# A change to a kernel

A Trainium2 kernel in raw Bass. Each change is traced through the code before it is run; then its result is given, and at the end why.

## The inputs

From the reference program:

~~~python
D_MODEL = 1024
BATCH = 1
SEQ = 512
DEPTH = 2
GRID_W = 64
CTX_LEN = 256
HEAD_DIM = 64
N_HEADS_TOTAL = D_MODEL // HEAD_DIM
A_HEADS = N_HEADS_TOTAL // 2
A_KV_HEADS = A_HEADS // 4
A_REP = A_HEADS // A_KV_HEADS
B_HEADS = N_HEADS_TOTAL // 4
C_HEADS = N_HEADS_TOTAL // 4
DIFF_DIM = HEAD_DIM // 2
WIN_H_MAX = 8
WIN_W = 16
Q_BLOCK = 128
FFN_DIM = ((8 * D_MODEL // 3 + 127) // 128) * 128
ROPE_THETA = 10000.0
EPS = 1e-6
IN_SIZES = (A_HEADS * HEAD_DIM, A_KV_HEADS * HEAD_DIM, A_KV_HEADS * HEAD_DIM,
            B_HEADS * HEAD_DIM, B_HEADS * HEAD_DIM, B_HEADS * HEAD_DIM,
            C_HEADS * HEAD_DIM, C_HEADS * HEAD_DIM, C_HEADS * HEAD_DIM)
IN_COLS = A_HEADS * HEAD_DIM + 2 * A_KV_HEADS * HEAD_DIM + 3 * B_HEADS * HEAD_DIM + 3 * C_HEADS * HEAD_DIM
CHUNK = 64
QBLOCK = 128
MIX_WIDTH = D_MODEL
CONV_WIDTH = MIX_WIDTH // 4
CONV_K = 3
ATT_WIDTH = (MIX_WIDTH - CONV_WIDTH) // 2
DSA_HEADS = ATT_WIDTH // HEAD_DIM
ROPE_DIM = HEAD_DIM // 4
def setup_inputs(seed=0):
    out = dict(first_inputs(seed))
    for name, value in second_inputs(seed + 1).items():
        if name != "x":
            out[name + "_2"] = value
    return out
def setup_inputs(seed=0):
    import zlib
    import numpy as np
    out = dict(_drawn_inputs(seed))
    spreads = {}
    factors = {'b_ada': 3.048,
     'g_norm1': 8.0,
     'gq_a': 8.0,
     'gk_a': 8.0,
     'gq_b': 8.0,
     'gk_b': 8.0,
     'rpb_b': 8.0,
     'gq_c': 8.0,
     'gk_c': 8.0,
     'lambda_q1': 8.0,
     'lambda_k1': 8.0,
     'lambda_q2': 8.0,
     'lambda_k2': 6.825,
     'g_subln': 21.672,
     'g_norm2': 8.0,
     'conv_b': 8.0,
     'rel_bias_2': 3.241}
    for name, (base, spread) in spreads.items():
        noise = np.random.default_rng([zlib.crc32(name.encode()), seed]).standard_normal(out[name].shape)
        drawn = base * np.exp(spread * noise) if base else spread * noise
        out[name] = __import__('jax').numpy.asarray(drawn.astype(out[name].dtype))
    for name, factor in factors.items():
        out[name] = (out[name] * factor).astype(out[name].dtype)
    return out
~~~

## The kernel

This version passes the check below. Parts that the changes do not touch are left out, as marked.

~~~python
import math
from contextlib import ExitStack
import numpy as np
import concourse.bass as bass
from concourse import mybir
F32 = mybir.dt.float32
F32R = mybir.dt.float32r
I32 = mybir.dt.int32
ALU = mybir.AluOpType
ACT = mybir.ActivationFunctionType
AX = mybir.AxisListType
P = 128
D = 1024
KT = D // P
SEQ = 512
CTX = 256
MEM = 256
DEPTH = 2
GRID_W = 64
# ... lines 20 to 23 left out
FT = FFN // P
# ... lines 25 to 33 left out
NRAW = 3
NSPLIT = 3
# ... lines 36 to 38 left out
    half = dim // 2
    inv = (10000.0 ** (-np.arange(0, half, 2, dtype=np.float32) / half)).astype(np.float32)
    t = np.arange(SEQ)
    row, col = (t // GRID_W).astype(np.float32), (t % GRID_W).astype(np.float32)
# ... lines 43 to 45 left out
def constant_arrays():
    i = np.arange(P)
    eye = (i[:, None] == i[None, :]).astype(np.float32)
    mean = np.full((P, P), 1.0 / D, np.float32)
    blk64 = (i[:, None] // 64 == i[None, :] // 64).astype(np.float32)
    blk32 = (i[:, None] // 32 == i[None, :] // 32).astype(np.float32)
    pair = np.zeros((P, P), np.float32)
    pair[i[::2] + 1, i[::2]] = -1.0
    pair[i[::2], i[::2] + 1] = 1.0
    half_d = np.zeros((P, P), np.float32)
    freq = np.zeros((P, 2), np.float32)
    half_i = np.zeros((P, P), np.float32)
    for mat, period, half, c in ((half_d, 64, 8, 0), (half_i, 32, 4, 1)):
# ... lines 59 to 64 left out
    q = np.arange(P) % 64
    start = np.clip(q - WIN_W // 2, 0, GRID_W - WIN_W)
    kc = np.arange(GRID_W)
# ... lines 68 to 74 stand in the diff
def param_columns():
# ... lines 76 to 83 left out
PCOL, NPARAM = param_columns()
NGRP = -(-NPARAM // P)
GAINS = ("gq_a", "gk_a", "gq_b", "gk_b", "gq_c", "gk_c", "g_subln")
# ... lines 87 to 115 left out
            add(("mix_in", l), "w_in_2", l, 0, KT, tile["pieces"])
# ... lines 117 to 124 left out
        for step in ffn_steps(GROUPS_2, 1):
# ... lines 126 to 132 left out
ADA_FIRST = 4
# ... lines 134 to 144 left out
TOKENS = {"x": SEQ, "c": CTX}
# ... lines 146 to 179 left out
    before = [m for m in range(j) if m % 2 == j % 2 and ("blk" in tiles[m] or is_value(tiles[m]))]
# ... lines 181 to 194 left out
INDEX_FIRST, CONV_STEP = 5, 17
# ... lines 196 to 203 left out
def build(nc, A, out, counts):
# ... lines 205 to 210 left out
    def mark(name, key, by=1):
        totals[name] = totals.get(name, 0) + by
        assert (name, key) not in marked, (name, key)
        marked.add((name, key))
        counts[name, key] = totals[name]
        return sems[name], by
    def at(name, key):
        if strict:
            return sems[name], counts[name, key]
        return sems[name], counts.get((name, key), 1)
    marked = set()
    strict = bool(counts)
    with ctx:
        def sb(name, shape, dt=F32, where=ctx):
            return where.enter_context(nc.sbuf_tensor(name, shape, dt))
        XT = sb("x_t", [P, KT, SEQ])
        CT = sb("ctx_t", [P, KT, CTX])
        HH = sb("h_hi", [P, KT, SEQ], F32R)
        HL = sb("h_lo", [P, KT, SEQ], F32R)
        RAW = sb("w_raw", [P, NRAW, KT, P])
        WH = sb("w_hi", [P, NSPLIT, KT, P], F32R)
        WL = sb("w_lo", [P, NSPLIT, KT, P], F32R)
# ... lines 233 to 239 stand in the diff
        SILU = sb("silu_c", [P, KT, 2])
        SILUS = sb("silu_split", [P, KT, 4], F32R)
        SEL = sb("sum_split", [4, 2])
        HG = sb("head_gain", [P, 2, len(GAINS)])
        LAM = sb("lam", [P, 2, 4])
        RELC = sb("rel_const", [P, 12])
# ... lines 246 to 252 left out
        IW = sb("idx_weights", [P, 4, 8])
# ... lines 254 to 269 stand in the diff
        def prm_range(name, i, n):
            c = PCOL[name][0] + i
            return PRM[:, :, :].rearrange("p g c -> p (g c)")[:, c:c + n]
        ph = ExitStack()
        XN = sb("x_nat", [P, 6, D], where=ph)
        PROWS = sb("param_rows", [P, NGRP, P], where=ph)
        RPBR, RELR = RSTD[0:120, 0:P], RSTD[0:12, P:SEQ]
        WA = sb("w_ada_first", [P, 4, KT, 4 * P], where=ph)
# ... lines 278 to 280 left out
        QK = sb("qk_t", [P, 13, SEQ + CTX], where=ph)
# ... lines 282 to 285 left out
        AROW = sb("ada_rows", [4, 4 * P], where=ph)
# ... lines 287 to 297 left out
        TBK = sb("rel_bias_t", [P, 6, 256], where=ph)
        DMASK = sb("sel_mask", [P, 4, SEQ], where=ph)
# ... lines 300 to 314 left out
        ph = ExitStack()
# ... lines 316 to 328 stand in the diff
                     "rot_done", "rope_step", "scores_done", "bias_step", "neg_max", "exp_done", "mix_step", "sum_recip", "recip_turned", "recip_copied",
# ... lines 330 to 351 left out
        def wide(slot):
# ... lines 353 to 363 stand in the diff
                            sp.dma_start(to, view).then_inc(*mark("rows_in", (name, a), 16))
                for i, name in enumerate(("lambda_q1", "lambda_k1", "lambda_q2", "lambda_k2")):
                    for l in range(DEPTH):
                        sp.dma_start(LAMV[:, l, i, :], A[name][l:l + 1, :].broadcast_to([P, 32])).then_inc(
# ... lines 368 to 376 stand in the diff
                        sp.wait_ge(*at("first_lo", 4 * ADA_FIRST - 1))
                    else:
                        sp.wait_ge(*at("h_hi", (("n1", "c", l), 0)))
                if n < 4:
                    sp.dma_start(ROPE[:, n, :], A["const_rope"][:, n, :]).then_inc(*mark("rope_in", (l, n), 16))
                    return
                if (l, n) == (0, 4):
                    sp.wait_ge(*at("pad_written", "rpb"))
                part, h = (n - 4) // B_HEADS, (n - 4) % B_HEADS
                row = (l * B_HEADS + h) * 15 + 1 - part
                sp.dma_start(TB[64 * part:64 * part + 64, h, :, :],
                             bass.AP(RPB_PAD.tensor, row * 64 * P + 63, [[P - 1, 64], [64 * P, 14], [1, 64]])).then_inc(
                                 *mark("tab_in", ("win", l) if n == 11 else (l, n), 16))
# ... lines 390 to 408 stand in the diff
                    src = pieces[0][2]
                    w = A[name][layer, :, src:src + P]
                    for half in range(2):
                        sp.dma_start(RAW[64 * half:64 * half + 64, c % NRAW, 0:4, :],
                                     w[256 * half:256 * half + 256, :].rearrange("(k p) n -> p k n", p=64)).then_inc(
# ... lines 414 to 417 left out
                if name == "w_ada":
                    src = pieces[0][2]
# ... lines 420 to 431 left out
        def tok(S):
            return TOK[:, RMS.index(S), 0:TOKENS[S[1]] // P]
        LN_MEAN, LN_VAR, LN_STD, LN_SHIFT = (TOK[:, len(RMS) + i, :] for i in range(4))
        def rms_bank(S):
# ... lines 436 to 443 stand in the diff
            return S[0] in ("ln2", "ln3") and k % 4 != 3
# ... lines 445 to 601 left out
        def _(pool):
# ... lines 603 to 607 left out
            for c, (name, _, _, nk, _) in enumerate(CHUNKS):
                if c in norms:
                    S = norms[c]
                    for k in range(KT):
                        if lo_on_pool(S, k):
                            pool.wait_ge(*at("h_hi", (S, k)))
                            nc.gpsimd.tensor_tensor(HL[:, k, :], XT[:, k, :], HH[:, k, :].bitcast(F32),
# ... lines 615 to 623 stand in the diff
            def stage_end():
# ... lines 625 to 635 left out
            def weights(c):
                w = (WH[:, c % NSPLIT], WL[:, c % NSPLIT])
                pe.wait_ge(*at("w_lo", c))
                return w
            def tile_t(c, out_ap, acts, T, nk=KT, normed=None):
                w = weights(c)
# ... lines 642 to 653 stand in the diff
                                             IDENT)
# ... lines 655 to 661 stand in the diff
                for t in range(column.shape[1]):
                    m = pe.matmul(PS[:, bank, t * P:(t + 1) * P], column[:, t:t + 1].broadcast_to([P, P]), IDENT, start=True,
                                  stop=True)
# ... lines 665 to 677 stand in the diff
                    pe.wait_ge(*at("v_copied" if is_value(tiles[p]) else "blk_std", (S, p)))
            def turn_values(S, j, T):
                for t in range(T // P):
                    m = pe.transpose(PS[:, 4 + j % 2, t * P:(t + 1) * P], SQ[j % 2][:, t * P:(t + 1) * P], IDENT)
                m.then_inc(*mark("v_turned", (S, j)))
            def ada_product(out_ap, hi, lo, j):
                for k in range(2):
                    for n, w in enumerate((hi, lo)):
                        m = pe.matmul(out_ap, SILUS[:, 2 * j + k, :], w[:, k, :], start=(j == 0 and k == 0 and n == 0),
                                      stop=(j == 3 and k == 1 and n == 1))
                return m
# ... lines 689 to 697 left out
            def ada_turn(rows, out):
                for n in range(4):
                    m = pe.matmul(out(n), rows[:, n * P:(n + 1) * P], SEL[:, :], start=True, stop=True)
                return m
# ... lines 702 to 858 left out
            def layer_norm(S, mem_tiles=None):
# ... lines 860 to 865 left out
                tok_sum(RSTD, 4, b + 3, 4).then_inc(*mark("stat_done", S))
# ... lines 867 to 870 left out
                pe.wait_ge(*at("tok_mean", S))
# ... lines 872 to 910 stand in the diff
                    attend(attention_plan_1(s, l))
                    stage_end()
                    out_proj(("out", s, l), IDS["out", s, l], TOKENS[s])
                    rms_stat(("n2", s, l))
# ... lines 915 to 921 stand in the diff
                        before_last=turn_mem if l == DEPTH - 1 else None)
                    if l + 1 < DEPTH:
                        rms_stat(("n1", s, l + 1))
# ... lines 925 to 930 stand in the diff
                            pe.wait_ge(*at("rope_step", (("mix_in", l), 2, "sum")))
                            pe.wait_ge(*at("v_copied", (("mix_in", l), 3)))
# ... lines 933 to 938 left out
                project(("mix_in", l), mixer_tiles(), IDS["mix_in", l], SEQ, {0: HALF_D, 2: HALF_I},
                        ("ln3", l - 1) if l else None, logits)
# ... lines 941 to 979 left out
        def _(act):
# ... lines 981 to 985 left out
            def split(c):
                nk = KT if CHUNKS[c][0] == "w_ada" else CHUNKS[c][3]
                act.wait_ge(*at(f"w_loaded{c % NRAW}", c))
                if c >= NSPLIT:
                    act.wait_ge(*at("w_used", c - NSPLIT))
                nc.scalar.activation(WH[:, c % NSPLIT, 0:nk, :], RAW[:, c % NRAW, 0:nk, :], ACT.Copy).then_inc(
                    *mark("w_hi", c))
# ... lines 993 to 1006 stand in the diff
                warmed.append(n)
                nc.scalar.activation(WARM[:, n:n + 1], EPSC[:, 0:1], ACT.Sqrt)
            def square(S, tile, k, ready):
                act.wait_ge(*ready)
                if k >= 4:
                    act.wait_ge(*at("sum_step", (S, max(k - 4, 1))))
                nc.scalar.activation(SQ4[k % 4][:, 0:tile.shape[1]], tile, ACT.Square).then_inc(*mark("sq_ready", (S, k)))
            def rms_std(S):
                act.wait_ge(*at("stat_done", S))
                nc.scalar.activation(tok(S), rms_sums(S), ACT.Sqrt, bias=EPSC[:, 0:1]).then_inc(
                    *mark("tok_std", S))
# ... lines 1018 to 1034 left out
                                act.wait_ge(*at("v_turned" if is_value(tiles[p]) else "blk_done", (S, p)))
# ... lines 1036 to 1196 left out
            def layer_norm(S, cs=None, evict=None):
# ... lines 1198 to 1205 left out
                for k in range(KT):
# ... lines 1207 to 1210 left out
                    nc.scalar.activation(XT[:, k, :], XT[:, k, :], ACT.Identity, bias=prm(name + "_b_2", S[1] * KT + k),
                                         scale=prm(name + "_g_2", S[1] * KT + k)).then_inc(*mark("x_ready", (S, k)))
                    if S != ("ln3", DEPTH - 1):
                        act.wait_ge(*at("x_ready", (S, k)))
                        nc.scalar.activation(HH[:, k, :], XT[:, k, :], ACT.Copy).then_inc(*mark("h_hi", (S, k)))
            act.dma_start(PACK[:, :], A["const_pack"]).then_inc(*mark("consts_in", "pack", 16))
            act.wait_ge(*at("zeroed", "prows"))
            pieces = [piece for name in FIRST_ROWS for piece in row_pieces(name)]
            for n, (a, to, view) in enumerate(pieces):
# ... lines 1220 to 1269 stand in the diff
                    out_proj(("out", s, l), IDS["out", s, l], TOKENS[s], XT if s == "x" else CT, rms=("n2", s, l))
# ... lines 1271 to 1281 left out
            for l in range(DEPTH):
                if l == 0:
                    act.dma_start(POSI[:, :], A["positions_2"][0:1, :].broadcast_to([P, SEQ])).then_inc(
                        *mark("tab_in", ("pos", l), 16))
# ... lines 1286 to 1293 stand in the diff
                        nc.scalar.activation(ROPE2[:, i, :], ROPE2[:, i, :], ACT.Sin).then_inc(*mark("trig_act", (l, i)))
# ... lines 1295 to 1306 left out
                project(("mix_in", l), mixer_tiles(), IDS["mix_in", l], SEQ, QK2, 0, beside)
# ... lines 1308 to 1348 left out
        def _(dve):
# ... lines 1350 to 1354 left out
            def own(name, key, ins):
                ins.then_inc(*mark(name, key))
                dve.wait_ge(*at(name, key))
            def lo(name, key, out_ap, full, hi):
                nc.vector.tensor_tensor(out_ap, full, hi.bitcast(F32), ALU.subtract).then_inc(*mark(name, key))
            def add_square(S, k, T, total):
                if k == 0:
                    return
                for m in ((0, 1) if k == 1 else (k,)):
                    dve.wait_ge(*at("sq_ready", (S, m)))
                own("sum_step", (S, "total" if k == KT - 1 else k), nc.vector.tensor_tensor(
                    total[:, 0:T], SQ4[0][:, 0:T] if k == 1 else total[:, 0:T], SQ4[k % 4][:, 0:T], ALU.add))
# ... lines 1367 to 1379 stand in the diff
                for k in range(KT + 1):
# ... lines 1381 to 1420 left out
                        own("rope_step", (S, j, "cos"), nc.vector.tensor_tensor(q, q, tables[:, t["rope"], 0:T], ALU.mult))
                        nc.vector.tensor_tensor(q, q, r, ALU.add).then_inc(*mark("rope_step", (S, j, "sum")))
# ... lines 1423 to 1455 left out
                own("sum_step", ((ln, "mean"), "total" if k == KT - 1 else k), nc.vector.tensor_tensor(
                    ACC[:, :], x[:, 0, :] if k == 1 else ACC[:, :], x[:, k, :], ALU.add))
                if k == KT - 1:
                    add_square((ln, "var"), k, T, RSTD)
            def out_proj(S, cs, T, x, gate, rms=None, ln=None):
                for n in range(KT):
                    residual(S, n, cs[n], PS[:, lin_bank(n), 0:T], n, T, x, gate(n), ALPHA)
                    beside_residual(S, n, n, T, x, rms, ln)
            def attend(att):
                S, steps, turns, groups, PTt = att["S"], att["steps"], att["turns"], att["groups"], att["PT"]
# ... lines 1466 to 1471 stand in the diff
                            ps = scores(att, i, lane)
# ... lines 1473 to 1483 left out
                                    own("bias_step", (S, i, lane, n), nc.vector.tensor_tensor_reduce(
                                        ps[:, a:b], ps[:, a:b], bias, 1.0, TAKEN, ALU.add, ALU.max, BMAX[:, c:c + 1]))
# ... lines 1486 to 1648 left out
            nc.vector.tensor_copy(PRM[:, 0, :], PS[:, 6, 0:P]).then_inc(*mark("param_step", "first_rows"))
            nc.vector.tensor_copy(PRM[:, PCOL["c"][0] // P, c0:c0 + 16], PS[:, 6, P + c0:P + c0 + 16]).then_inc(
                *mark("turned_taken", "first_rows"))
            dve.wait_ge(*at("consts_in", "pack"))
            own("param_step", "sel", nc.vector.tensor_tensor(SEL[:, :], IDENT[0:4, 0:2], IDENT[0:4, 2:4], ALU.add))
            def late_params():
# ... lines 1655 to 1663 stand in the diff
                for l in range(DEPTH):
                    v = LAMV[:, l, :, :].rearrange("p (a b) d -> p a b d", b=2)
                    own("param_step", ("lam_prod", l),
                        nc.vector.tensor_tensor(prod[:, l], v[:, :, 0, :], v[:, :, 1, :], ALU.mult))
                    nc.vector.tensor_reduce(LAM[:, l, 2:4], prod[:, l], AX.X, ALU.add).then_inc(
                        *mark("param_step", "lam_sum" if l else ("lam_sum", l)))
            def lam_ends():
                dve.wait_ge(*at("param_act", "lam_exp"))
                for l in range(DEPTH):
                    lam_init = 0.8 - 0.6 * math.exp(-0.3 * l)
                    own("param_step", ("lam_diff", l), nc.vector.tensor_tensor(LAM[:, l, 3:4], LAM[:, l, 1:2],
                                                                              LAM[:, l, 0:1], ALU.subtract))
                    own("param_step", ("neg_lam", l), nc.vector.tensor_scalar(LAM[:, l, 2:3], LAM[:, l, 3:4], -lam_init,
                                                                             None, ALU.add))
                    nc.vector.tensor_scalar(HG[:, l, 6:7], prm("gains", l * len(GAINS) + 6), 1.0 - lam_init, None,
                                            ALU.mult).then_inc(*mark("param_step", ("g_sub", l)))
# ... lines 1680 to 1683 left out
            def gain_mod(l, a, b):
                for w, name in enumerate(("g_norm1", "g_norm2")):
                    if not a <= 8 + 24 * w < b:
                        continue
                    for s in range(2):
# ... lines 1689 to 1716 stand in the diff
                                                    ALU.add).then_inc(*mark("bias_step", ("window", l, h)))
                        dve.wait_ge(*at("rope_in", (l, 3)))
# ... lines 1719 to 1723 left out
                for s in streams(l):
# ... lines 1725 to 1731 left out
                    out_proj(("out", s, l), IDS["out", s, l], TOKENS[s], CT if si else XT,
# ... lines 1733 to 1739 stand in the diff
                    norm(("n2", s, l), x, TOKENS[s], lambda k: GMOD[:, l, 1, si, k:k + 1],
                         lambda k: MOD[:, l, 24 + k, si:si + 1])
                    ffn(("ffn", s, l), IDS["ffn", s, l], TOKENS[s], l, GROUPS_1, 2, x,
                        lambda k: MOD[:, l, 40 + k, si:si + 1], rms=("n1", s, l + 1) if l + 1 < DEPTH else None,
                        first="x" if l == DEPTH - 1 else None, before_last=turn_mem if l == DEPTH - 1 else None)
                    stage_end()
            for l in range(DEPTH):
# ... lines 1747 to 1774 left out
                def beside(step):
# ... lines 1776 to 1781 left out
                    for n in index_logits(step):
# ... lines 1783 to 1792 left out
                        if h == 7:
                            last = DMASK[:, t, t * P:nk]
                            own("idx_step", (l, t, "causal"), nc.vector.tensor_tensor(last, last, CAUSAL, ALU.add))
                    if index_rounds(step) is not None:
# ... lines 1797 to 1800 left out
                            own("idx_step", (l, t, r, "out"), nc.vector.match_replace(sc, TOP8[:, :], sc, TAKEN))
# ... lines 1802 to 1814 stand in the diff
                    own("trig_step", (l, "float"), nc.vector.tensor_copy(TMP[0], POSI[:, :]))
                    angles((2, 3))
                project(("mix_in", l), mixer_tiles(), IDS["mix_in", l], SEQ, QK2, 0, ROPE2,
                        lambda t: DV[:, :, :] if t["kind"] == "dv" else VN2[:, :, t["col"]:t["col"] + P], beside)
# ... lines 1819 to 1864 left out
~~~

## The check

Each version is built for the chip and then run in the instruction-level simulator with its race detector on. The run must end, and the outputs must be finite and agree with the reference within bounds. A version can fail by a data race, a semaphore race, a deadlock, NaN or inf, wrong values, a read of memory that it has not written, or a refusal by the build. The simulator fills memory that was never written with NaN and refuses most reads of bytes that still belong to an earlier tile.

## Change 1, to the kernel above

~~~diff
--- before.py
+++ after.py
@@ -68,7 +68,8 @@
     inside = (kc[None, :] >= start[:, None]) & (kc[None, :] < start[:, None] + WIN_W)
     window = np.where(inside, 0.0, NEG).astype(np.float32)
     causal = np.where(i[None, :] // CHUNK <= i[:, None] // CHUNK, 0.0, NEG).astype(np.float32)
-    pack = np.concatenate([eye, mean, blk64, blk32, pair, half_d, half_i, causal, window, freq], axis=1)
+    head = np.tile(np.array([0.125, 1.0, 0.125, 1.0, 32.0 ** -0.5, 1.0], np.float32), (P, 1))
+    pack = np.concatenate([eye, eye[::-1], blk64, blk32, pair, half_d, half_i, causal, window, freq, head, mean[:, :1]], axis=1)
     ca, sa = axial_tables(64)
     cc, sc = axial_tables(32)
     return {"const_pack": pack, "const_rope": np.stack([ca, sa, cc, sc], axis=1)}
@@ -233,7 +234,7 @@
         ACC = sb("acc", [P, SEQ])
         RSTD = sb("rstd", [P, SEQ])
         WORK = sb("work", [P, 4 * 768])
-        PACK = sb("const_sb", [P, 8 * P + 64 + 2])
+        PACK = sb("const_sb", [P, 8 * P + 64 + 2 + 6 + 1])
         PRM = sb("params", [P, NGRP, P])
         MOD = sb("mod", [P, DEPTH, 48, 2])
         GMOD = sb("gain_mod", [P, DEPTH, 2, 2, KT])
@@ -254,16 +255,18 @@
         TOK = sb("tok_stats", [P, 11, 4])
         WARM = sb("table_warm", [P, 16])
         PS = ctx.enter_context(nc.psum_tensor("psum", [P, 8, 512], F32))
-        IDENT, MEAN, BLK64, BLK32, PAIR, HALF_D, HALF_I, CAUSAL = (PACK[:, i * P:(i + 1) * P] for i in range(8))
+        IDENT, FLIP, BLK64, BLK32, PAIR, HALF_D, HALF_I, CAUSAL = (PACK[:, i * P:(i + 1) * P] for i in range(8))
         WINDOW = PACK[:, 8 * P:8 * P + 64]
         FREQ = PACK[:, 8 * P + 64:8 * P + 66]
+        HEAD_SCALE = PACK[:, 8 * P + 66:8 * P + 72]
+        MEAN = PACK[:, 8 * P + 72:8 * P + 73]
         BLK = (BLK64, BLK32)
         SQ = [WORK[:, 512 * i:512 * i + 512] for i in range(2)]
         TMP = [WORK[:, 1024 + 512 * i:1536 + 512 * i] for i in range(2)]
         SQ4 = SQ + TMP
         MEMN = WORK[:, 0:2 * D].rearrange("p (i c) -> p i c", i=2)
         PROBS = {width: [WORK[:, width * i:width * (i + 1)] for i in range(4 * 768 // width)] for width in (512, 768)}
-        TMP_ROWS = [WORK[0:4, 512 * b:512 * b + 512] for b in range(ADA_FIRST)]
+        FIRST_ROW = WORK[0:4, 2048 + 3 * P:2048 + 7 * P]
         def prm(name, i):
             c = PCOL[name][0] + i
             return PRM[:, c // P, c % P:c % P + 1]
@@ -316,13 +319,13 @@
         OUTS = sb("out_nat", [P, 4, D], where=ph)
         ph.close()
         RPB_PAD = nc.dram_tensor("rpb_pad", (120, 64, P), F32).ap()
-        REL_PAD = nc.dram_tensor("rel_pad", (12, P, 384), F32).ap()
+        REL_PAD = nc.dram_tensor("rel_pad", (12, 384), F32).ap()
         for i in range(NRAW):
             sem(f"w_loaded{i}")
         for i in range(4):
             sem(f"ada_in{i}")
         for name in ("w_hi", "w_lo", "w_used", "stage_end", "consts_in", "lam_in", "rows_in", "first_rows_in", "x_in", "ctx_in", "mem_in",
-                     "bias_in", "rel_in", "rope_in", "tab_in", "bias2_in", "pad_written", "rel_written", "sq_summed", "zeroed", "x_ready", "ada_ready", "first_hi", "first_lo", "first_used", "ada_rows", "ada_turned", "ada_taken", "v_turned", "mem_hi_made", "mem_lo_made", "turned", "turned_taken", "param_step", "param_act",
+                     "bias_in", "rel_in", "rope_in", "tab_in", "bias2_in", "pad_written", "rel_written", "rel_flipped", "zeroed", "x_ready", "first_turned", "first_hi", "first_lo", "first_used", "ada_rows", "ada_turned", "ada_taken", "v_turned", "mem_hi_made", "mem_lo_made", "turned", "turned_taken", "param_step", "param_act",
                      "ada_done", "sq_ready", "sum_step", "stat_done", "tok_step", "tok_var", "tok_std", "tok_rstd", "tok_mean", "rstd_spread", "mean_spread",
                      "shift_done", "shifted", "norm_step", "norm_mid", "h_hi", "h_lo", "h_lo_pool",
                      "lin_done", "raw_copied", "raw_squared", "v_copied", "blk_done", "blk_std", "qk_step",
@@ -353,11 +356,21 @@
             return slot.rearrange("p k c -> p (k c)").rearrange("p (k n) -> p k n", n=4 * P)
         @block.sync
         def _(sp):
+            def gain_rows():
+                for l in range(DEPTH):
+                    for i, name in enumerate(GAINS):
+                        c = PCOL["gains"][0] + l * len(GAINS) + i
+                        w = A[name].shape[1]
+                        to = PROWS[c % P:c % P + 1, c // P, :].rearrange("p (r w) -> p r w", w=w)
+                        sp.dma_start(to, A[name][l:l + 1, :].unsqueeze(1).broadcast_to([1, P // w, w])).then_inc(
+                            *mark("rows_in", (name, l), 16))
             for i in range(4):
+                if i == 3:
+                    sp.wait_ge(*at("turned", "first_rows"))
+                    gain_rows()
                 w = A["w_ada"][0, :, i * 4 * P:(i + 1) * 4 * P].rearrange("(k p) n -> p k n", p=P)
                 sp.dma_start(WA[:, i, :, :], w).then_inc(*mark(f"ada_in{i}", "first", 16))
             def rest_of_rows():
-                sp.wait_ge(*at("turned", "first_rows"))
                 for name in PCOL:
                     if name not in FIRST_ROWS + ("gains",):
                         for a, to, view in row_pieces(name):
@@ -368,9 +381,7 @@
                             *mark("lam_in", "last" if (i, l) == (3, DEPTH - 1) else (name, l), 16))
                 sp.dma_start(RELC[:, :], bass.AP(A["rel_reversed"].tensor, 0, [[0, P], [REL_SIZE, 12]]),
                              allow_slow_non_contiguous=True).then_inc(*mark("rows_in", "rel_const", 16))
-                sp.wait_ge(*at("bias_in", "rpb"))
-                sp.dma_start(RPB_PAD, RPBR[:, :].unsqueeze(1).broadcast_to([120, 64, P])).then_inc(
-                    *mark("pad_written", "rpb", 16))
+            rest_of_rows()
             def table(l, n):
                 if n == 0:
                     if l == 0:
@@ -390,19 +401,15 @@
             tables = {IDS["qkv", "c", l][0] + TABLE_LAG + n: (l, n) for l in range(DEPTH) for n in range(12)}
             rel = IDS["ffn", "x", 0]
             for c, (name, layer, k0, nk, pieces) in enumerate(CHUNKS):
-                if c == NRAW:
-                    rest_of_rows()
                 if c - 1 in tables:
                     table(*tables[c - 1])
                 if c == rel[6]:
                     sp.wait_ge(*at("zeroed", "rows"))
                     sp.dma_start(RELR[:, 127:127 + REL_SIZE], A["rel_reversed"].rearrange("l h r -> (l h) r")).then_inc(
                         *mark("rel_in", "last", 16))
-                if c in rel[20:24]:
-                    n = 3 * (c - rel[20])
+                if c == rel[20]:
                     sp.wait_ge(*at("zeroed", "rel"))
-                    sp.dma_start(REL_PAD[n:n + 3], RELR[n:n + 3, :].unsqueeze(1).broadcast_to([3, P, 384])).then_inc(
-                        *mark("rel_written", "last" if n == 9 else n, 16))
+                    sp.dma_start(REL_PAD[:, :], RELR[:, :]).then_inc(*mark("rel_written", "last", 16))
                 if c >= NRAW:
                     sp.wait_ge(*at("w_lo", c - NRAW))
                 if name == "w_out":
@@ -436,8 +443,11 @@
             return 2 if S[0] == "n1" else 6
         def rms_sums(S):
             if S[0] == "n1" and S[2] == 0:
-                return PS[:, 0:TOKENS[S[1]] // P, 8 * int(S[1] == "c")]
+                return PS[:, int(S[1] == "c"), 0:TOKENS[S[1]] // P]
             return PS[:, rms_bank(S), 0:TOKENS[S[1]] // P]
+        FIRST_TURNS = (3, 3, 3, 3, 4, 5)
+        def first_squares(n):
+            return [(("n1", "xc"[m // KT], 0), m % KT) for m in (2 * n - 12, 2 * n - 11) if 0 <= m < 2 * KT]
         def ln_bank(S):
             return 0 if S[0] == "ln3" else 4
         def lo_on_pool(S, k):
@@ -615,9 +625,11 @@
                                                     ALU.subtract).then_inc(*mark("h_lo_pool", (S, k)))
                 nk = KT if name == "w_ada" else nk
                 pool.wait_ge(*at("w_hi", c))
-                nc.gpsimd.tensor_tensor(WL[:, c % NSPLIT, 0:nk, :], RAW[:, c % NRAW, 0:nk, :],
-                                        WH[:, c % NSPLIT, 0:nk, :].bitcast(F32), ALU.subtract).then_inc(
-                                            *mark("w_lo", c))
+                step = 2 if name in ("w_in", "w_in_2") else nk
+                for k in range(0, nk, step):
+                    m = nc.gpsimd.tensor_tensor(WL[:, c % NSPLIT, k:k + step, :], RAW[:, c % NRAW, k:k + step, :],
+                                                WH[:, c % NSPLIT, k:k + step, :].bitcast(F32), ALU.subtract)
+                m.then_inc(*mark("w_lo", c))
         @block.tensor
         def _(pe):
             stage = [0]
@@ -642,12 +654,12 @@
                 product(out_ap, lambda a, k: w[a][:, k, :], lambda b, k: acts[b][:, k, 0:T], nk, normed).then_inc(
                     *mark("w_used", c))
             H = (HH, HL)
-            def turn_in(S, n):
-                for i in range(n):
+            def turn_in(S, ns):
+                for i in ns:
                     for half in range(2):
-                        b = (2 * i + half) % 8
-                        if 2 * i + half >= 8:
-                            pe.wait_ge(*at("turned_taken", (S, 2 * i + half - 8)))
+                        b = (2 * i + half) % 4
+                        if 2 * i + half >= 4:
+                            pe.wait_ge(*at("turned_taken", (S, 2 * i + half - 4)))
                         rows = MEMN if S == "mem" else XN
                         for k in range(4):
                             m = pe.transpose(PS[:, b, k * P:(k + 1) * P], rows[:, i, (4 * half + k) * P:(4 * half + k + 1) * P],
@@ -655,7 +667,7 @@
                         m.then_inc(*mark("turned", (S, 2 * i + half)))
             def tok_sum(sums, n, bank, col):
                 for t in range(n):
-                    m = pe.matmul(PS[:, bank, col + t:col + t + 1], sums[:, t * P:(t + 1) * P], MEAN[:, 0:1], start=True,
+                    m = pe.matmul(PS[:, bank, col + t:col + t + 1], sums[:, t * P:(t + 1) * P], MEAN, start=True,
                                   stop=True)
                 return m
             def tok_rows(bank, column):
@@ -665,13 +677,17 @@
                 return m
             def rms_stat(S):
                 pe.wait_ge(*at("sum_step", (S, "total")))
-                tok_sum(ACC, TOKENS[S[1]] // P, rms_bank(S), 0).then_inc(*mark("stat_done", S))
+                bank = rms_bank(S)
+                if S[0] == "n1" and S[2] == 0:
+                    bank = int(S[1] == "c")
+                    pe.wait_ge(*at("turned_taken", ("in", 11)))
+                tok_sum(ACC, TOKENS[S[1]] // P, bank, 0).then_inc(*mark("stat_done", S))
             def spread(S):
                 pe.wait_ge(*at("tok_rstd", S))
                 tok_rows(7, tok(S)).then_inc(*mark("rstd_spread", S))
             def ln_shift(ln, S):
                 pe.wait_ge(*at("resid", (S, 0 if ln[0] != "ln3" else KT * (len(GROUPS_2) - 1))))
-                pe.matmul(PS[:, ln_bank(ln) + 2, :], MEAN, XT[:, 0, :], start=True, stop=True).then_inc(*mark("shift_done", ln))
+                pe.matmul(PS[:, ln_bank(ln) + 2, :], MEAN.broadcast_to([P, P]), XT[:, 0, :], start=True, stop=True).then_inc(*mark("shift_done", ln))
             def aux_bank_free(S, tiles, j):
                 p = aux_before(tiles, j)
                 if p is not None:
@@ -872,39 +888,40 @@
                 tok_rows(b + 1, LN_SHIFT).then_inc(*mark("mean_spread", S))
                 if mem_tiles is not None:
                     mem_tiles([2, 3])
+            def first_turn(b):
+                pe.wait_ge(*at("ada_rows", (0, b)))
+                ada_turn(FIRST_ROW, lambda n: PS[:, 4, 8 * b + 2 * n:8 * b + 2 * n + 2]).then_inc(*mark("first_turned", b))
             pe.wait_ge(*at("consts_in", "pack"))
             pe.wait_ge(*at("first_rows_in", "last"))
             pe.wait_ge(*at("zeroed", "prows"))
             pe.transpose(PS[:, 6, 0:P], PROWS[:, 0, :], IDENT)
             pe.transpose(PS[:, 6, P:2 * P], PROWS[:, PCOL["c"][0] // P, :], IDENT).then_inc(*mark("turned", "first_rows"))
-            pe.wait_ge(*at("x_in", "last"))
-            pe.wait_ge(*at("ctx_in", "last"))
             pe.wait_ge(*at("turned_taken", "first_rows"))
-            turn_in("in", 6)
-            pe.wait_ge(*at("turned_taken", ("in", 11)))
             pe.wait_ge(*at("param_step", "silu_lo"))
             for n in range(4 * ADA_FIRST):
                 pe.wait_ge(*at("first_lo", n))
-                ada_product(PS[0:4, 4 + n // 4, :], wide(WH[:, n % NSPLIT]), wide(WL[:, n % NSPLIT]), n % 4).then_inc(
-                    *mark("first_used", n))
-                S, k = ("n1", "xc"[n // KT], 0), n % KT
-                pe.wait_ge(*at("sq_ready", (S, k)))
-                for t in range(TOKENS[S[1]] // P):
-                    m = pe.matmul(PS[:, t, 8 * (n // KT):8 * (n // KT) + 1], SQ4[k % 4][:, t * P:(t + 1) * P], MEAN[:, 0:1], start=k == 0,
-                                  stop=k == KT - 1)
-                m.then_inc(*(mark("stat_done", S) if k == KT - 1 else mark("sq_summed", (S, k))))
-            for b in range(ADA_FIRST):
-                pe.wait_ge(*at("ada_rows", (0, b)))
-                m = ada_turn(TMP_ROWS[b], lambda n: PS[:, 4, 8 * b + 2 * n:8 * b + 2 * n + 2])
-            m.then_inc(*mark("ada_ready", "first"))
-            pe.wait_ge(*at("rows_in", "rel_const"))
-            pe.wait_ge(*at("first_rows_in", "gains"))
-            for g in range(1, NGRP):
-                m = pe.transpose(PS[:, 5, (g - 1) * P:g * P], PROWS[:, g, :], IDENT)
-            m.then_inc(*mark("turned", "params"))
+                r = (n + 2) % NSPLIT
+                ada_product(PS[0:4, 4 + n // 4, :], wide(WH[:, r]), wide(WL[:, r]), n % 4).then_inc(*mark("first_used", n))
+                for i, after in enumerate(FIRST_TURNS):
+                    if after == n:
+                        pe.wait_ge(*(at("x_in", 3) if i < 4 else at("ctx_in", 5)))
+                        turn_in("in", [i])
+                for S, k in first_squares(n - 1):
+                    if k == KT - 1:
+                        rms_stat(S)
+                if n % 4 == 1 and n > 4:
+                    first_turn(n // 4 - 1)
+            first_turn(ADA_FIRST - 1)
+            def late_params():
+                pe.wait_ge(*at("rows_in", "rel_const"))
+                for g in range(1, NGRP):
+                    m = pe.transpose(PS[:, 5, (g - 1) * P:g * P], PROWS[:, g, :], IDENT)
+                m.then_inc(*mark("turned", "params"))
             for l in range(DEPTH):
                 for s in ("c", "x"):
                     spread(("n1", s, l))
+                    if (s, l) == ("c", 0):
+                        late_params()
                     project(("qkv", s, l), qkv_tiles(s, l), IDS["qkv", s, l], TOKENS[s], {0: PAIR, 2: PAIR}, ("n1", s, l))
                     stage_end()
                 for s in streams(l):
@@ -915,7 +932,7 @@
                     stage_end()
                 def turn_mem():
                     pe.wait_ge(*at("mem_in", "last"))
-                    turn_in("mem", 2)
+                    turn_in("mem", range(2))
                 for s in streams(l):
                     spread(("n2", s, l))
                     ffn(("ffn", s, l), IDS["ffn", s, l], TOKENS[s], GROUPS_1, 2, ("n2", s, l),
@@ -925,6 +942,15 @@
                     stage_end()
             for l in range(DEPTH):
                 def logits(step):
+                    if CONV_STEP - 4 <= step < CONV_STEP - 1:
+                        pair = step - CONV_STEP + 4
+                        if pair == 0:
+                            pe.wait_ge(*at("bias2_in", (l, 5)))
+                            pe.wait_ge(*at("rope_step", (("mix_in", l), 7, "sin")))
+                        if pair == 2:
+                            pe.wait_ge(*at("bias_step", ("rel", l, 0)))
+                        pe.matmul(PS[:, 6 + pair % 2, :], FLIP, TBK[:, 2 * pair:2 * pair + 2, :], start=True, stop=True).then_inc(
+                            *mark("rel_flipped", (l, pair)))
                     for n in index_logits(step):
                         t, h = INDEX_STEPS[n]
                         if n == 0:
@@ -993,14 +1019,6 @@
             def split_ahead(c):
                 if c + AHEAD < len(CHUNKS):
                     split(c + AHEAD)
-            def gain_rows():
-                for l in range(DEPTH):
-                    for i, name in enumerate(GAINS):
-                        c = PCOL["gains"][0] + l * len(GAINS) + i
-                        w = A[name].shape[1]
-                        to = PROWS[c % P:c % P + 1, c // P, :].rearrange("p (r w) -> p r w", w=w)
-                        act.dma_start(to, A[name][l:l + 1, :].unsqueeze(1).broadcast_to([1, P // w, w])).then_inc(
-                            *mark("first_rows_in", "gains" if (l, i) == (DEPTH - 1, len(GAINS) - 1) else (name, l), 16))
             warmed = []
             def warm_sqrt():
                 n = len(warmed)
@@ -1220,50 +1238,55 @@
                 act.dma_start(to, view).then_inc(*mark("first_rows_in", "last" if n == len(pieces) - 1 else a, 16))
             for i in range(6):
                 src = A["x"][0, i * P:(i + 1) * P, :] if i < 4 else A["ctx"][0, (i - 4) * P:(i - 3) * P, :]
-                act.dma_start(XN[:, i, :], src).then_inc(*mark("x_in" if i < 4 else "ctx_in", "last" if i in (3, 5) else i, 16))
+                act.dma_start(XN[:, i, :], src).then_inc(*mark("x_in" if i < 4 else "ctx_in", i, 16))
             act.wait_ge(*at("zeroed", "rpb"))
             act.dma_start(RPBR[:, 48:79], A["rpb_b"].rearrange("l h a b -> (l h a) b")).then_inc(*mark("bias_in", "rpb", 16))
-            act.wait_ge(*at("turned", "first_rows"))
-            gain_rows()
             act.wait_ge(*at("turned_taken", "first_rows"))
             c0 = PCOL["c"][0] % P
             silu_in = PRM[:, PCOL["c"][0] // P, c0:c0 + 16].rearrange("p (s k) -> p k s", s=2)
             nc.scalar.activation(SILU[:, :, :], silu_in, ACT.Silu).then_inc(*mark("param_act", "silu"))
             act.wait_ge(*at("param_act", "silu"))
             nc.scalar.activation(SILUS[:, :, 0:2], SILU[:, :, :], ACT.Copy).then_inc(*mark("param_act", "silu_hi"))
+            def first_row(b):
+                act.wait_ge(*at("first_used", 4 * b + 3))
+                if b:
+                    act.wait_ge(*at("first_turned", b - 1))
+                nc.scalar.activation(FIRST_ROW, PS[0:4, 4 + b, :], ACT.Copy).then_inc(*mark("ada_rows", (0, b)))
             for n in range(4 * ADA_FIRST):
-                S, k = ("n1", "xc"[n // KT], 0), n % KT
-                if k == 0:
-                    act.wait_ge(*at("turned_taken", ("in", 11 if n else 7)))
-                if n >= 4:
-                    before = ("n1", "xc"[(n - 4) // KT], 0)
-                    act.wait_ge(*(at("stat_done", before) if (n - 4) % KT == KT - 1 else
-                                  at("sq_summed", (before, (n - 4) % KT))))
-                T = TOKENS[S[1]]
-                nc.scalar.activation(SQ4[k % 4][:, 0:T], (XT, CT)[n // KT][:, k, 0:T], ACT.Square).then_inc(
-                    *mark("sq_ready", (S, k)))
                 if n % 4 == 0:
                     act.wait_ge(*at(f"ada_in{n // 4}", "first"))
                 if n >= NSPLIT:
                     act.wait_ge(*at("first_used", n - NSPLIT))
-                nc.scalar.activation(wide(WH[:, n % NSPLIT]), WA[:, n // 4, n % 4 * 2:n % 4 * 2 + 2, :], ACT.Copy).then_inc(
+                nc.scalar.activation(wide(WH[:, (n + 2) % NSPLIT]), WA[:, n // 4, n % 4 * 2:n % 4 * 2 + 2, :], ACT.Copy).then_inc(
                     *mark("first_hi", n))
-            act.wait_ge(*at("stat_done", ("n1", "c", 0)))
-            for b in range(ADA_FIRST):
-                act.wait_ge(*at("first_used", 4 * b + 3))
-                nc.scalar.activation(TMP_ROWS[b], PS[0:4, 4 + b, :], ACT.Copy).then_inc(*mark("ada_rows", (0, b)))
-            rms_std(("n1", "c", 0))
-            rms_std(("n1", "x", 0))
+                if n == 4:
+                    act.wait_ge(*at("bias_in", "rpb"))
+                    act.dma_start(RPB_PAD, RPBR[:, :].unsqueeze(1).broadcast_to([120, 64, P])).then_inc(
+                        *mark("pad_written", "rpb", 16))
+                for S, k in first_squares(n):
+                    if S[1] == "c" and k < 4:
+                        m = KT - 4 + k
+                        act.wait_ge(*at("sum_step", (("n1", "x", 0), m if m < KT - 1 else "total")))
+                    T = TOKENS[S[1]]
+                    square(S, (XT if S[1] == "x" else CT)[:, k, 0:T], k, at("turned_taken", ("in", 7 if S[1] == "x" else 11)))
+                if n % 4 == 1 and n > 4:
+                    first_row(n // 4 - 1)
+                if n == 4 * ADA_FIRST - 2:
+                    rms_std(("n1", "x", 0))
+                    rms_std(("n1", "c", 0))
             for c in range(AHEAD):
+                act.wait_ge(*at("first_used", 4 * ADA_FIRST - NSPLIT + c))
                 split(c)
-            act.wait_ge(*at("param_step", "lam_sum"))
-            nc.scalar.activation(LAM[:, :, 0:2], LAM[:, :, 2:4], ACT.Exp).then_inc(*mark("param_act", "lam_exp"))
+            first_row(ADA_FIRST - 1)
             for l in range(DEPTH):
                 for s in ("c", "x"):
                     T, x = TOKENS[s], XT if s == "x" else CT
                     norm(("n1", s, l), T, lambda k: MOD[:, l, k, int(s == "c"):int(s == "c") + 1])
                     project(("qkv", s, l), qkv_tiles(s, l), IDS["qkv", s, l], TOKENS[s], QK, SEQ if s == "c" else 0)
                     stage_end()
+                if l == 0:
+                    act.wait_ge(*at("param_step", "lam_sum"))
+                    nc.scalar.activation(LAM[:, :, 0:2], LAM[:, :, 2:4], ACT.Exp).then_inc(*mark("param_act", "lam_exp"))
                 for s in streams(l):
                     attend(attention_plan_1(s, l))
                     stage_end()
@@ -1286,8 +1309,7 @@
                 if l == 0:
                     act.wait_ge(*at("rel_written", "last"))
                 for h in range(6):
-                    act.dma_start(TBK[:, h, :], bass.AP(REL_PAD.tensor, (l * 6 + h) * P * 384 + 127, [[383, P], [1, 256]])
-                                  ).then_inc(*mark("bias2_in", (l, h), 16))
+                    act.dma_start(TBK[:, h, :], bass.AP(REL_PAD.tensor, (l * 6 + h) * 384, [[1, P], [1, 256]])).then_inc(*mark("bias2_in", (l, h), 16))
                 def sines(tables):
                     for i in tables:
                         act.wait_ge(*at("trig_step", (l, i, "max")))
@@ -1367,13 +1389,13 @@
             def rms_rstd(S):
                 dve.wait_ge(*at("tok_std", S))
                 nc.vector.reciprocal(tok(S), tok(S)).then_inc(*mark("tok_rstd", S))
-            def turn_in(S, n, dst):
-                for i in range(n):
+            def turn_in(S, ns, dst):
+                for i in ns:
                     for half in range(2):
                         dve.wait_ge(*at("turned", (S, 2 * i + half)))
                         d, t = dst(i)
                         nc.vector.tensor_copy(d[:, 4 * half:4 * half + 4, t * P:(t + 1) * P],
-                                              PS[:, (2 * i + half) % 8, :].rearrange("p (k c) -> p k c", c=P)).then_inc(
+                                              PS[:, (2 * i + half) % 4, :].rearrange("p (k c) -> p k c", c=P)).then_inc(
                                                   *mark("turned_taken", (S, 2 * i + half)))
             def norm(S, src, T, gain, bias):
                 dve.wait_ge(*at("rstd_spread", S))
@@ -1466,6 +1488,8 @@
                 prob = att["prob"]
                 w = att["nt"] * P
                 for i in range(len(steps) + 5):
+                    if S == ("att", "x", 0) and i == 2:
+                        lam_ends()
                     if i < len(steps):
                         st = steps[i]
                         for lane in range(2):
@@ -1655,9 +1679,9 @@
                 dve.wait_ge(*at("turned", "params"))
                 own("param_step", "prm", nc.vector.tensor_copy(PRM[:, 1:NGRP, :], PS[:, 5, 0:(NGRP - 1) * P].rearrange(
                     "p (g c) -> p g c", c=P)))
-                for i, scale in enumerate((0.125, 1.0, 0.125, 1.0, 32.0 ** -0.5, 1.0)):
-                    src = prm_range("gains", 0, 2 * len(GAINS)).rearrange("p (l i) -> p l i", i=len(GAINS))[:, :, i]
-                    nc.vector.tensor_scalar(HG[:, :, i], src, scale, None, ALU.mult).then_inc(*mark("param_step", ("hg", i)))
+                src = prm_range("gains", 0, 2 * len(GAINS)).rearrange("p (l i) -> p l i", i=len(GAINS))[:, :, 0:6]
+                nc.vector.tensor_tensor(HG[:, :, 0:6], src, HEAD_SCALE.unsqueeze(1).broadcast_to([P, 2, 6]),
+                                        ALU.mult).then_inc(*mark("param_step", "hg"))
             def lam_sums():
                 prod = WORK[:, 2048 + 2 * P:2048 + 3 * P].rearrange("p (l a d) -> p l a d", l=2, a=2)
                 dve.wait_ge(*at("lam_in", "last"))
@@ -1689,28 +1713,34 @@
                         nc.vector.scalar_tensor_tensor(GMOD[:, l, w, s, :], MOD[:, l, 8 + 24 * w:16 + 24 * w, s], 1.0,
                                                        prm_range(name, l * KT, KT), ALU.add, ALU.mult).then_inc(
                                                            *mark("param_step", ("gmod", l, w, s)))
-            turn_in("in", 6, lambda i: (XT, i) if i < 4 else (CT, i - 4))
             dve.wait_ge(*at("param_act", "silu_hi"))
             lo("param_step", "silu_lo", SILUS[:, :, 2:4], SILU[:, :, :], SILUS[:, :, 0:2])
             for n in range(4 * ADA_FIRST):
                 dve.wait_ge(*at("first_hi", n))
-                lo("first_lo", n, wide(WL[:, n % NSPLIT]), WA[:, n // 4, n % 4 * 2:n % 4 * 2 + 2, :], wide(WH[:, n % NSPLIT]))
-            lam_sums()
-            dve.wait_ge(*at("ada_ready", "first"))
+                r = (n + 2) % NSPLIT
+                lo("first_lo", n, wide(WL[:, r]), WA[:, n // 4, n % 4 * 2:n % 4 * 2 + 2, :], wide(WH[:, r]))
+                for i, after in enumerate(FIRST_TURNS):
+                    if after == n:
+                        turn_in("in", [i], lambda i: (XT, i) if i < 4 else (CT, i - 4))
+                for S, k in first_squares(n):
+                    if S[1] == "c" and k == 1:
+                        dve.wait_ge(*at("stat_done", ("n1", "x", 0)))
+                    add_square(S, k, TOKENS[S[1]], ACC)
+            rms_rstd(("n1", "x", 0))
+            rms_rstd(("n1", "c", 0))
+            dve.wait_ge(*at("first_turned", ADA_FIRST - 1))
             own("param_step", ("mod", 0), take_mod(0, 0, 4 * ADA_FIRST, PS[:, 4, 0:8 * ADA_FIRST]))
             gain_mod(0, 0, 4 * ADA_FIRST)
-            late_params()
-            rms_rstd(("n1", "c", 0))
-            rms_rstd(("n1", "x", 0))
             for l in range(DEPTH):
                 for s in ("c", "x"):
                     si = int(s == "c")
                     x = CT if si else XT
                     norm(("n1", s, l), x, TOKENS[s], lambda k: GMOD[:, l, 0, si, k:k + 1],
                          lambda k: MOD[:, l, k, si:si + 1])
+                    if (s, l) == ("c", 0):
+                        late_params()
+                        lam_sums()
                     if not si:
-                        if l == 0:
-                            lam_ends()
                         dve.wait_ge(*at("tab_in", ("win", l)))
                         for h in range(B_HEADS):
                             nc.vector.tensor_tensor(TB[:, h], TB[:, h], WINDOW.unsqueeze(1).broadcast_to([P, 14, 64]),
@@ -1733,7 +1763,7 @@
                              lambda k: MOD[:, l, 16 + k, si:si + 1], rms=("n2", s, l))
                     stage_end()
                 def turn_mem():
-                    turn_in("mem", 2, lambda i: (CT, i))
+                    turn_in("mem", range(2), lambda i: (CT, i))
                 for s in streams(l):
                     si = int(s == "c")
                     x = CT if si else XT
@@ -1802,13 +1832,18 @@
                         if r == TOPK // 8 - 1:
                             own("idx_step", (l, t, "mask"), nc.vector.tensor_scalar(sc, sc, TAKEN / 2, NEG, ALU.is_gt,
                                                                                    ALU.mult))
+                    if CONV_STEP - 3 <= step < CONV_STEP:
+                        pair = step - CONV_STEP + 3
+                        ps = PS[:, 6 + pair % 2, :].rearrange("p (h c) -> p h c", h=2)
+                        dve.wait_ge(*at("rel_flipped", (l, pair)))
+                        nc.vector.tensor_copy(TBK[:, 2 * pair:2 * pair + 2, 0:P], ps[:, :, 0:P]).then_inc(
+                            *mark("bias_step", ("rel_low", l, pair)))
+                        nc.vector.tensor_tensor(TBK[:, 2 * pair:2 * pair + 2, P:2 * P], ps[:, :, P:2 * P],
+                                                CAUSAL.unsqueeze(1).broadcast_to([P, 2, P]), ALU.add).then_inc(
+                                                    *mark("bias_step", ("rel", l, pair)))
                     if step == CONV_STEP:
                         short_conv()
                     if step == CONV_STEP + 2:
-                        dve.wait_ge(*at("bias2_in", (l, 5)))
-                        for h in range(6):
-                            nc.vector.tensor_tensor(TBK[:, h, P:2 * P], TBK[:, h, P:2 * P], CAUSAL, ALU.add).then_inc(
-                                *mark("bias_step", ("causal", l, h)))
                         nc.vector.tensor_copy(DMASK[:, 0, 0:P], CAUSAL).then_inc(*mark("bias_step", ("first", l)))
                 if l == 0:
                     dve.wait_ge(*at("tab_in", ("pos", l)))
~~~

### Trace

1. The hunks in order.
 - Constants: the pack gains FLIP, six head scales and one mean column. PACK becomes 8*128+64+2+6+1 = 1097 wide.
 - FIRST_ROW replaces TMP_ROWS. REL_PAD shrinks to (12, 384).
 - Semaphores: `sq_summed` and `ada_ready` go; `rel_flipped` and `first_turned` come.
 - SP: gain rows move here, rest_of_rows comes earlier, the RPB_PAD write leaves, REL_PAD becomes one DMA.
 - First rms sums use banks 0 and 1. Pool splits its subtract for w_in.
 - PE: turns use banks 0..3 inside the first loop, first_turn is per block, late_params (bank 5) moves after the first spread, and flip matmuls use banks 6/7.
 - ACT: first loop rewritten, with split waits and a later lam_exp.
 - DVE: loop rewritten, late_params and lam_sums moved after the first norm, lam_ends moved into attend, flips taken.

2. Pack. The parts are 8 blocks of 128, then 64, 2, 6, 1, which match the slices 1024, 1088, 1090, 1096. MEAN is [P,1]; `MEAN.broadcast_to([P, P])` is the same stationary form as `column[:, t:t + 1].broadcast_to([P, P])`. Every element is 1/D as before. Closed.

3. Row loads. Does `rows_in` at "rel_const" cover the gains? The gains are marked at i == 3 and rel_const is last in rest_of_rows, so its count is the full total. PROWS writes follow `sp.wait_ge(*at("turned", "first_rows"))`, and PE reached that after `zeroed`. `x_in` at 3 and `ctx_in` at 5 are also full totals.

4. First loop, split slots. n=0 uses slot 2, n=1 slot 0, n=15 slot 2. ACT waits first_used n-3 before refilling, and DVE's WL write follows first_hi n. The last three, 13, 14, 15, sit in slots 0, 1, 2, and `first_used, 4 * ADA_FIRST - NSPLIT + c` gives 13+c for chunk c in slot c. ACT's first_row(3) also waits first_used 15. Closed.

5. First loop, cycles. At n=3 DVE issues first_lo 3 and takes turns 0..7; PE does product 3 and then those turns, each waiting for the half four earlier. At n=5 PE takes context tile 5 and then waits ada_rows 0, which ACT writes after first_hi 5 and first_used 3. No cycle appears.
 Squares: n=6 gives x k=0,1; n=9 gives x 6,7; n=13 gives c 6,7. DVE reaches x total at n=9, and PE sums it at n=10 after product 10. DVE waits stat_done x at n=10 after issuing first_lo 10, so PE can get there. At n=14 ACT waits both stats after first_hi 14, and PE sums c after product 14. SQ4 reuse by c k=0..3 waits x sums 4, 5, 6, total. Closed.

6. FIRST_ROW is WORK 2432..2944; SQ4 ends at 2048 and prod is 2304..2432, so they are disjoint. ACT rewrites it only after first_turned b-1. Bank 4 is free of rows once ada_rows 0 is met, and the turns write disjoint columns with no open group. DVE reads bank 4 after first_turned 3. Banks 0/1 for the sums wait turned_taken 11. Closed.

7. late_params, PE side. After `spread(("n1", "c", 0))` PE transposes PROWS into `PS[:, 5, (g - 1) * P:g * P]`, marks `turned`, and enters project for qkv c. PROWS shares bytes with later-phase tensors; QK writes follow `w_used`, which follows these transposes on PE, whose matmuls complete in program order per the Trainium skill's TensorE page. That side closes.

8. late_params, DVE side. DVE runs all of norm c, then waits `turned, params` and copies `PS[:, 5, 0:(NGRP - 1) * P]` into PRM. Question: what keeps PE from writing bank 5 before that copy ends?
 The printed PE code after the transposes has no wait on param_step. Project's auxiliary products alternate by tile parity: `turn_values` writes `PS[:, 4 + j % 2, ...]`, and `aux_bank_free` guards the pair by `aux_before`, which picks an earlier tile of the same parity. For j=1 there is none, so `if p is not None` yields no wait. The first odd tile therefore takes bank 5 unguarded.

9. Does another chain order it? Before the change the copy stood ahead of norm c in DVE order, so PE's h_lo waits for tile 0 implied that it was done. Now the copy follows norm c, and h_hi/h_lo say nothing about it. Weights come from ACT and Pool (`w_hi`, `w_lo`). The raw copy and square are on ACT, judging by its `blk_done`/`v_turned` wait. A later odd tile waits `blk_std`, whose visible counterpart is also ACT work. A PE wait on a rotation result from DVE would close it, but DVE waits `rope_in` only in the `not si` branch, so context tiles seem unrotated. The body of project is left out, so its order is not fully visible.

10. Consequence. PE write and DVE read of bank 5 would be unordered. The Trainium skill's PSUM page says two engines on one bank and quadrant at once are a collision and must be semaphore-guarded. In time DVE is probably early, but no printed semaphore says so.

11. Rest, HG. The write lacks `own`, but lam_sums follows with `own("lam_prod")` at a higher param_step count. lam_exp waits lam_sum, and lam_ends waits lam_exp inside attend x, after ACT has issued it. No cycle.

12. Flip. TBK loads REL[p+c]; FLIP gives REL[127-p+c], equal to the old 127+383p-384p+c. The highest index is 382 < 384. DVE overwrites TBK after rel_flipped; pair 2 on bank 6 waits `rel` pair 0, and DVE finishes low before rel. Other users of banks 6/7 at those steps are left out; the `rope_step` 7 wait points at the last rotation. RPB_PAD on ACT keeps its bias_in wait. Values agree.

13. Weighing. Loops, slots and values close. The one open access is bank 5: DVE's moved parameter copy against PE's first odd auxiliary write, where the old order through norm is lost. The forecast is a data race on that bank, with doubt because project's body is not printed.

Verdict before the run: it fails with a data race (chance of passing: 42 in 100).

### Result

The version failed with a data race.

~~~text
RaceCondition: Single-core race (core 0)
READ(gain_mod) without proper synchronization with prior op WRITE(gain_mod) which is DVE instruction #55, but this READ is only synchronized with DVE instructions through #53.
Prior Instruction I-30254 : DVE TensorScalarPtr out=[dt.float32@gain_mod_set+8:[[64, 128], [1, 8]]] in=[dt.float32@mod_set+17:[[192, 128], [2, 8]], 1, dt.float32@params_set+96:[[640, 128], [1, 8]]] op0=AluOpType.add reverse0=False op1=AluOpType.mult reverse1=False apply_transpose=False is_tensor_scalar_addr=False is_scalar_tensor_tensor=True is_tensor_tensor_scan=False negate_second_output=False  update:S[param_step]++1
Current Instruction I-30256 : DVE TensorScalarPtr wait:S[rstd_spread]>=1 out=[dt.float32@work_set+1024:[[3072, 128], [1, 256]]] in=[dt.float32@ctx_t_set:[[2048, 128], [1, 256]], dt.float32@gain_mod_set+8:[[64, 128], [1, 1]], dt.float32@psum_set+3584:[[4096, 128], [1, 256]]] op0=AluOpType.mult reverse0=False op1=AluOpType.mult reverse1=False apply_transpose=False is_tensor_scalar_addr=False is_scalar_tensor_tensor=True is_tensor_tensor_scan=False negate_second_output=False  update:S[norm_mid]++1
~~~

## Trying a fix

The message names the read of GMOD at offset 8, layer 0, context stream, in the first `norm`. Its writer is DVE #55, the second product of `gain_mod(0, 0, 4 * ADA_FIRST)`, while DVE is synchronized only through #53. `gain_mod` increments `param_step` with a bare `then_inc`; the wait on `("mod", 0)` stands before it. Formerly `late_params()` followed, and its `own("param_step", "prm", ...)` waited for a later count, which also covered both gain products. Moving `late_params()` behind `norm` removed that wait; `rstd_spread` comes from PE and covers no gain. The repair must supply a DVE wait on `("gmod", 0, 0, 1)` before `norm`, with the move kept. The same move exposes bank 5, as steps 8 to 10 found: PE needs a wait on `prm` before `project`.

~~~diff
--- before.py
+++ after.py
@@ -923,4 +923,5 @@
                     if (s, l) == ("c", 0):
                         late_params()
+                        pe.wait_ge(*at("param_step", "prm"))
                     project(("qkv", s, l), qkv_tiles(s, l), IDS["qkv", s, l], TOKENS[s], {0: PAIR, 2: PAIR}, ("n1", s, l))
                     stage_end()
@@ -1732,4 +1733,5 @@
             own("param_step", ("mod", 0), take_mod(0, 0, 4 * ADA_FIRST, PS[:, 4, 0:8 * ADA_FIRST]))
             gain_mod(0, 0, 4 * ADA_FIRST)
+            dve.wait_ge(*at("param_step", ("gmod", 0, 0, 1)))
             for l in range(DEPTH):
                 for s in ("c", "x"):
~~~

The DVE wait counts both gain products, so every later read of them is ordered. The PE wait holds bank 5 until the parameter copy has ended. It adds no visible cycle: `spread` and the transposes precede it, and the first context norm likely needs nothing further from PE. The remaining risk is another ordering that the moved parameter, lambda or flip work gave up, hidden behind the first message, in lines left out of `project`, `attend` or the mixer. Chance of passing: 70 in 100.

The patched version passed the check.

The pass confirms the DVE wait on `("gmod", 0, 0, 1)`, which cures the reported fault; the patched version was not run on a chip. The PE wait on `prm` is not proven alone: that `project` uses bank 5 unguarded is a guess at left-out lines. It also orders more than bank 5 needs: even the first context tile's products now wait for the copy behind norm c, so their overlap with that norm is given up.

## Why change 1 failed

The deciding rule comes from the message and the Trainium skill's VectorE page: DRAIN does not make a same-engine read-after-write safe. Before the change the `own` on "prm" protected the reads, and both `rms_rstd` calls stood behind the gain products, so the `rstd_spread` chain began after them as well. The page's measured case is a [P,1] scalar operand read stale by the next op. No other DVE compute stands between here, so a chip could be harmed too, unless the `rstd_spread` wait happens to stall long enough; not run.

The trace in hindsight. Right outcome, wrong cause: the trace blamed bank 5 between PE and DVE, while the message gives DVE against DVE on GMOD. Step 9 saw that the copy had stood ahead of norm c, but drew only the PE consequence; no step tested the GMOD writes against norm's read. Step 13 is false: "The one open access is bank 5"; the GMOD read was open and was not listed. Steps 8 to 10 rest on project's left-out body, and the runs do not settle bank 5: the first stopped at GMOD, and the patched version orders the bank with a PE wait on `prm`. The slot, square, offset and flip numbers in steps 2, 4, 5, 6 and 12 recount correctly.

To carry over. When a block holding a self-wait is moved later on VectorE or ScalarE, list every earlier bare `.then_inc` write that this wait covered, and check that each same-engine reader now ahead of the block still follows an explicit drain or some wait that covers the write, whether directly, by a later count or through another engine's chain.
